# A change to a kernel

A Trainium2 kernel in Tile. Each change is traced through the code before it is run; then its result is given, and at the end why.

## The inputs

From the reference program:

~~~python
D_MODEL = 1024
BATCH = 1
SEQ = 256
DEPTH = 1
N_HEADS_A = 8
HEAD_DIM = 64
N_KV_GROUPS = 2
Q_PER_GROUP = N_HEADS_A // N_KV_GROUPS
D_ATTN = N_HEADS_A * HEAD_DIM
D_KV = N_KV_GROUPS * HEAD_DIM
CMP_BLOCK = 32
CMP_STRIDE = 16
CMP_HIDDEN = 256
SLC_BLOCK = 64
N_SELECT = 16
N_LOCAL = 2
WINDOW = 512
Q_CHUNK = 128
ATTN_SCALE = HEAD_DIM ** -0.5
NEG = -1e30
FORCE_SCORE = 1e4
D_RNN = D_MODEL
N_RNN_BLOCKS = 16
RNN_BLOCK = D_RNN // N_RNN_BLOCKS
CONV_WIDTH = 4
LRU_C = 8.0
D_FF = 4 * D_MODEL
EPS = 1e-6
IN_SIZES = (D_ATTN, D_KV, D_KV, D_KV, D_KV, D_KV, D_KV, N_HEADS_A * 3, D_RNN, D_RNN, D_MODEL, D_MODEL)
IN_SPLITS = tuple(int(v) for v in np.cumsum(IN_SIZES)[:-1])
D_IN = int(sum(IN_SIZES))
NA_HEADS = 8
NB_HEADS = 8
NB_KV_HEADS = 2
GRID_W = 64
NA_KH_MAX = 8
NA_KW = 16
WIN = 128
BLOCK = 128
ROPE_THETA = 10000.0
D_FF_2 = 2816
WIDTH_A = NA_HEADS * HEAD_DIM
WIDTH_BQ = NB_HEADS * HEAD_DIM
WIDTH_BKV = NB_KV_HEADS * HEAD_DIM
_drawn_inputs = setup_inputs
def setup_inputs(seed=0):
    out = dict(first_inputs(seed))
    for name, value in second_inputs(seed + 1).items():
        if name != "x":
            out[name + "_2"] = value
    return out
def setup_inputs(seed=0):
    import zlib
    import numpy as np
    out = dict(_drawn_inputs(seed))
    spreads = {}
    factors = {'norm1_w': 6.506,
     'cmp_pos_k': 8.0,
     'cmp_pos_v': 3.28,
     'conv_b': 3.733,
     'lru_b_a': 8.0,
     'lru_b_i': 8.0,
     'norm2_w': 2.992,
     'ffn1_norm_2': 6.591,
     'mix_norm_2': 8.0,
     'na_rpb_2': 6.469,
     'sink_logit_2': 8.0,
     'ffn2_norm_2': 7.382,
     'final_norm_2': 2.737}
    for name, (base, spread) in spreads.items():
        noise = np.random.default_rng([zlib.crc32(name.encode()), seed]).standard_normal(out[name].shape)
        drawn = base * np.exp(spread * noise) if base else spread * noise
        out[name] = __import__('jax').numpy.asarray(drawn.astype(out[name].dtype))
    for name, factor in factors.items():
        out[name] = (out[name] * factor).astype(out[name].dtype)
    return out
~~~

## The kernel

This version passes the check below. Parts that the changes do not touch are left out, as marked.

~~~python
import numpy as np
import concourse.bacc as bacc
import concourse.bass as bass
import concourse.tile as tile
from concourse import mybir
from concourse.bass_utils import run_bass_kernel_spmd
F32 = mybir.dt.float32
F32R = mybir.dt.float32r
AF = mybir.ActivationFunctionType
ALU = mybir.AluOpType
AX = mybir.AxisListType
P = 128
T = 256
# ... lines 14 to 21 left out
class Plan:
# ... lines 23 to 26 left out
    def add(self, key, name, rows, cols):
# ... lines 28 to 56 left out
def _constants():
# ... lines 58 to 60 left out
    causal = np.zeros((P, 384))
# ... lines 62 to 71 left out
    band = np.abs(q[:, :, None] - np.arange(T)[None, None, :]) <= 128
# ... lines 73 to 100 left out
def _vectors(a):
    parts = [_cols(a["norm1_w"][0])]
# ... lines 103 to 106 left out
    first = np.ascontiguousarray(np.concatenate(parts, 1))
    parts = []
# ... lines 109 to 129 left out
class Prog:
    def __init__(self, nc, tc, ctx_pools, d, dbg=None):
        self.nc, self.tc, self.d, self.dbg = nc, tc, d, dbg
        self.pools = ctx_pools
# ... lines 134 to 137 left out
        for key, name, rows, cols in blocks:
            self.plan.add(key, name, rows, cols)
        self.steps.append((fn, [b[0] for b in blocks]))
# ... lines 141 to 194 left out
    def table(self, group, **kw):
        ins = self.nc.scalar.activation(**kw)
        if not self.groups or self.groups[-1][0] != group:
            self.groups.append((group, []))
        if len(self.groups) > 1:
            for before in self.groups[-2][1]:
                self.behind(ins, before)
        self.groups[-1][1].append(ins)
        return ins
    def ps(self, tag, name):
        return self.pools[tag].tile([P, 512], F32, tag=tag, name=name)
    def big(self, name, dt=F32, shape=(P, 8, T)):
        return self.pools["big"].tile(list(shape), dt, tag="big", name=name)
    def tmp(self, name, dt=F32, n=512, tag="tmp"):
        return self.pools["tmp"].tile([P, n], dt, tag=tag, name=name)
    def small(self, shape, name, dt=F32):
        return self.pools["sm"].tile(list(shape), dt, tag="sm" + str(int(np.prod(shape[1:]))), name=name)
    def mm3(self, out, wh, wl, xh, xl, start, stop, wside=True):
# ... lines 213 to 217 left out
        for r, (a, b) in enumerate(seq):
            mm(out, a, b, start=start and r == 0, stop=stop and r == 2, skip_group_check=True)
    def split2(self, hi, lo, src, scale=1.0):
        nc = self.nc
        if isinstance(scale, float) and scale == 1.0:
            nc.scalar.activation(out=hi, in_=src, func=AF.Copy)
            nc.vector.tensor_tensor(out=lo, in0=src, in1=hi.bitcast(F32), op=ALU.subtract)
        else:
            nc.scalar.activation(out=hi, in_=src, func=AF.Copy, scale=scale)
            nc.vector.scalar_tensor_tensor(out=lo, in0=src, scalar=scale, in1=hi.bitcast(F32), op0=ALU.mult, op1=ALU.subtract)
    def fm(self, tag, name, nk, npair, x, evac, rows=None, cols=None, lead=2, hold=2, after=None, pool="g"):
# ... lines 229 to 231 left out
        def part(p, k0, k1):
            blocks = [((tag, k, n), name, rows(k), cols(n)) for k in range(k0, k1) for n in (2 * p, 2 * p + 1)]
            def fn():
                if k0 == 0:
                    st[p] = self.ps(pool, f"{tag}_{p}")
                b = st[p]
                for k in range(k0, k1):
# ... lines 239 to 242 left out
                if k1 == nk:
# ... lines 244 to 262 left out
def build(nc, tc, d, out, es, dbg=None):
    pools = {}
    def pool(name, bufs, space=None):
        kw = {"space": space} if space is not None else {}
        pools[name] = es.enter_context(tc.tile_pool(name=name, bufs=bufs, **kw))
    pool("raw", 3)
    pool("whi", 5)
    pool("wlo", 5)
# ... lines 271 to 276 stand in the diff
    PS = bass.MemoryType.PSUM
    pool("g", 3, PS)
    pool("s", 2, PS)
    pool("t", 2, PS)
    pool("o", 1, PS)
    G = Prog(nc, tc, pools, d, dbg)
    one = pools["one"]
    V = {}
    S = {}
    def keep(name, shape, dt=F32):
        t = one.tile(list(shape), dt, tag=name, name=name)
        S[name] = t
        return t
# ... lines 290 to 292 left out
    def constants(key, names):
        n = sum(CONST[k].shape[1] for k in names)
        t = one.tile([P, n], F32, tag="cst", name=key)
        o = 0
        for k in names:
            w = CONST[k].shape[1]
            S[k] = t[:, o:o + w]
            o += w
        return nc.sync.dma_start(out=t, in_=d[key])
    def both(name, shape, n=None):
# ... lines 303 to 309 stand in the diff
            nc.tensor.matmul(hb, hot[:, :P], hot, start=True, stop=True)
        warm = G.small((P, 1), "warm")
        nc.vector.memset(warm, 1.0)
        nc.scalar.activation(out=warm, in_=warm, func=AF.Sigmoid)
        ones = keep("ones", (P, 2))
        nc.vector.memset(ones, 1.0)
        nc.vector.memset(keep("mhalf", (P, 2)), -0.5)
        res = G.big("res")
        S["res"] = res
        vec = keep("vec", (P, NVEC))
# ... lines 320 to 326 left out
        vec2 = keep("vec2", (P, NVEC2))
# ... lines 328 to 334 left out
        S["u0h"], S["u0l"] = G.big("u0h", F32R), G.big("u0l", F32R)
        for k in range(8):
            G.split2(S["u0h"][:, k, :], S["u0l"][:, k, :], res[:, k, :], V["norm1"][:, k:k + 1])
    def rstd_of(ss, name, n=2, add=EPS):
        v = G.small((P, n), "v_" + name)
        nc.vector.tensor_scalar(out=v, in0=ss, scalar1=1.0 / D, scalar2=add, op0=ALU.mult, op1=ALU.add)
        r = G.small((P, n), "rs_" + name)
        nc.gpsimd.tensor_tensor(out=r, in0=v, in1=S["mhalf"][:, :n], op=ALU.pow)
# ... lines 343 to 349 stand in the diff
        if scale is None:
            nc.scalar.activation(out=dst, in_=src, func=AF.Square)
        else:
            for k in range(2):
                nc.scalar.activation(out=dst[:, k * T:(k + 1) * T], in_=src[:, k * T:(k + 1) * T], func=AF.Square,
                                     scale=scale[:, k:k + 1])
        if p:
            nc.vector.tensor_tensor(out=S[key], in0=S[key], in1=dst, op=ALU.add)
    def sumsq_cols(keys):
        b = G.ps("t", "ssq_" + keys[0])
        v = b[:, :len(keys) * 4].rearrange("p (a i c) -> p a i c", a=len(keys), i=2)
        for a, key in enumerate(keys):
            nc.vector.tensor_tensor(out=S[key][:, :T], in0=S[key][:, :T], in1=S[key][:, T:], op=ALU.add)
            for i in range(2):
                nc.tensor.matmul(v[:, a, i, :], S[key][:, i * P:(i + 1) * P], S["ones"], start=True, stop=True)
        return v
    def bcast(col, name):
        b = G.ps("t", "bc_" + name)
        for i in range(2):
            nc.tensor.transpose(b[:, i * P:(i + 1) * P], col[:, i:i + 1].to_broadcast([P, P]), S["ident"])
        r = one.tile([P, T], F32, tag="rb_" + name[:1], name="rb_" + name)
        nc.scalar.activation(out=r, in_=b[:, :T], func=AF.Copy)
# ... lines 372 to 374 left out
    def pair(t, p):
        return t[:, 2 * p:2 * p + 2, :]
    def v2(b):
        return b.rearrange("p (k t) -> p k t", k=2)
    def norm_in(key, wkey, acc):
        def nxt(p):
            if p == 0:
                S[key + "h"] = G.big(key + "h", F32R)
                S[key + "l"] = G.big(key + "l", F32R)
            for k in (2 * p, 2 * p + 1):
                G.split2(S[key + "h"][:, k, :], S[key + "l"][:, k, :], S["res"][:, k, :], V[wkey][:, k:k + 1])
            sumsq_acc(acc, p, pair(S["res"], p).rearrange("p k t -> p (k t)"))
# ... lines 387 to 390 left out
    def norm_chain(v, name):
        ss = G.small((P, 2), "ssc" + name)
# ... lines 393 to 395 left out
        S["rb" + name] = bcast(r, name)
    G.step(setup)
    xu = lambda k: (S["u0h"][:, k, :], S["u0l"][:, k, :])
    def norm0():
        G.split_to(5)
        G.load_to(4)
# ... lines 402 to 408 stand in the diff
            if p:
                nc.vector.tensor_tensor(out=S["acc1"], in0=S["acc1"], in1=sq, op=ALU.add)
        norm_fin("acc1", "A")
    def ev_kcvc(p, b):
        S["kcvc"] = b
    def kcvc_fin():
        b = S["kcvc"]
        kv = G.tmp("kv_sb")
        nc.vector.tensor_tensor(out=v2(kv), in0=v2(b), in1=two(S["rbA"]), op=ALU.mult)
        S["cmpA"] = G.big("cmpA", shape=(P, 4, 512))
        src = S["cmpA"][:, 0:2, :].rearrange("p g (k t) -> p g k t", k=2)
        S["cmp_src"] = src
        kv3 = kv.rearrange("p (k t) -> p k t", k=2)
# ... lines 422 to 441 stand in the diff
        G.behind(nc.sync.dma_start(out=S["vec2"], in_=d["vec2"]), G.raw_ins[6])
# ... lines 443 to 448 stand in the diff
        gts = keep("gates", (P, 2, 24))
        hc = G.small((P, 2), "halfcol")
        nc.vector.tensor_scalar(out=hc, in0=S["colA"], scalar1=0.5, scalar2=None, op0=ALU.mult)
        banks = [G.ps("g", f"vg{i}") for i in range(2)]
        for k in range(8):
            wh, wl = G.wt(("vg", k))
            for i in range(2):
                sl = slice(i * P, (i + 1) * P)
                G.mm3(banks[i][:, :280], wh, wl, S["u0h"][:, k, sl], S["u0l"][:, k, sl], k == 0, k == 7, wside=False)
        for i in range(2):
            for br in range(2):
                h, l = (S[key][:, i, br].rearrange("p (u c) -> p u c", u=3)[:, 0:3:2, :] for key in ("vh", "vl"))
                src = banks[i][:, br * P:(br + 1) * P].rearrange("p (g c) -> p g c", g=2)
# ... lines 462 to 467 stand in the diff
        G.plan.close()
    def cmp_x():
        t = G.big("cmpB", F32R, (P, 2, 16, 64))
        S["cxs"] = t
        for kv in range(2):
            h, l = (t[:, kv, :, 32 * a:32 * a + 32].rearrange("p j (g n) -> p g j n", g=2) for a in range(2))
            src = S["cmp_src"][:, :, kv, :].rearrange("p g (n j e) -> p g j n e", n=16, j=8)[:, :, :, :, 0]
            for a in range(2):
                sl = slice(8 * a, 8 * a + 8)
                for g in range(2):
                    G.split2(h[:, g, sl, 0:15], l[:, g, sl, 0:15], src[:, g, :, a:a + 15])
            pos = V["pos"][:, kv, None, :, None].to_broadcast([P, 2, 16, 1])
            G.split2(h[:, :, :, 15:16], l[:, :, :, 15:16], pos)
    def cmp_w1(q):
        kv, j0 = q // 4, 4 * (q % 4)
        def fn():
            if q == 0:
                S["cmph"] = G.ps("t", "cmph")
            b = S["cmph"][:, kv * T:(kv + 1) * T]
            for j in range(j0, j0 + 4):
                w = G.wt(("cw1", kv, j))
                for r in range(2):
                    nc.tensor.matmul(b[:64, :], S["cxs"][:, kv, j, :], w[r], start=j == 0 and r == 0, stop=j == 15 and r == 1,
                                     skip_group_check=True)
            if q == 7:
                hs = G.tmp("cmp_hs")
# ... lines 494 to 496 left out
    def cmp_hT():
        b = G.ps("t", "cmphT")
# ... lines 499 to 503 left out
        hid = keep("cmp_hid", (P, 2, 2, 32))
        b3 = b[:, 0:128].rearrange("p (a c) -> p a c", a=4)
        nc.vector.tensor_copy(hid.rearrange("p a b c -> p (a b) c"), b3)
        pos = S["cmp_hid"].rearrange("p a b c -> p (a b) c")[:, :, 15:16]
        h3 = hid.rearrange("p a b (g n) -> p (a b) g n", g=2)
        for g in range(2):
            nc.vector.tensor_tensor(out=h3[:, :, g, 0:15], in0=h3[:, :, g, 0:15], in1=pos.to_broadcast([P, 4, 15]), op=ALU.add)
    def cmp_fin():
        hid = S["cmp_hid"]
        u = G.tmp("cmp_u")[:, 0:128].rearrange("p (a b c) -> p a b c", a=2, b=2)
        nc.vector.scalar_tensor_tensor(out=u, in0=hid, scalar=0.044715, in1=hid, op0=ALU.mult, op1=ALU.mult)
        nc.vector.scalar_tensor_tensor(out=u, in0=u, scalar=1.0, in1=hid, op0=ALU.add, op1=ALU.mult)
        nc.scalar.activation(out=u, in_=u, func=AF.Tanh, scale=float(np.sqrt(2.0 / np.pi)))
        nc.vector.scalar_tensor_tensor(out=hid, in0=u, scalar=1.0, in1=hid, op0=ALU.add, op1=ALU.mult)
    def cmp_w2():
        hid = S["cmp_hid"]
        rep = G.tmp("cmp_rep")[:, :256].rearrange("p (h r c) -> p h r c", h=2, r=4)
        nc.vector.tensor_copy(rep, hid[:, 1, :, None, :].to_broadcast([P, 2, 4, 32]))
        b = G.ps("t", "cmpo")
        for ht in range(2):
            nc.tensor.matmul(b[:, 0:32], V["w2k"][:, ht, :], hid[:, 0, ht, :], start=ht == 0, stop=ht == 1)
# ... lines 525 to 533 stand in the diff
        t = one.tile([P, 1536], F32R, tag="side", name="vc_parts")
        S["vch"], S["vcl"] = t[:, 0:512], t[:, 512:1024]
        G.split2(S["vch"], S["vcl"], vc, 0.5)
    def gate_cols(j=None):
        g5 = S["gates"].rearrange("p i (s j b) -> p i s j b", s=2, j=4)
        return g5
    def cmp_attn():
# ... lines 541 to 552 stand in the diff
        nc.vector.tensor_tensor(out=t3, in0=t3, in1=mx[:, :, None].to_broadcast([P, 16, 16]), op=ALU.subtract)
        G.table("exp", out=t, in_=t, func=AF.Exp)
        nc.vector.tensor_tensor(out=t, in0=t, in1=S["cmp_ok"], op=ALU.mult)
        sm = G.small((P, 16), "cmpsum")
        nc.vector.tensor_reduce(out=sm, in_=t3, axis=AX.X, op=ALU.add)
        nc.vector.tensor_scalar(out=sm, in0=sm, scalar1=1e-20, scalar2=None, op0=ALU.max)
        rc = G.small((P, 16), "cmprc")
        nc.vector.reciprocal(rc, sm)
        f = G.small((P, 16), "cmpf")
        for i in range(2):
            nc.vector.tensor_tensor(out=f[:, 8 * i:8 * i + 8].rearrange("p (j s) -> p j s", j=4),
                                    in0=rc[:, 8 * i:8 * i + 8].rearrange("p (j s) -> p j s", j=4),
                                    in1=S["gates"][:, i, :].rearrange("p (s j b) -> p j s b", s=2, j=4)[:, :, :, 0], op=ALU.mult)
        nc.vector.tensor_tensor(out=t3, in0=t3, in1=f[:, :, None].to_broadcast([P, 16, 16]), op=ALU.mult)
        pt = G.ps("t", "cmppt")
# ... lines 568 to 585 stand in the diff
            o = slice(i * T, i * T + T)
            for s in range(2):
                nc.tensor.matmul(bs[s][:, o], q(s, i), kh(s), start=True, stop=False, skip_group_check=True)
# ... lines 589 to 637 stand in the diff
            res.append((h, l))
        return res
    def pv(o, pts, v, causal, start, stop):
        for kb in range(2):
            c0, c1 = (0, T) if kb == 0 else (T, 384 if causal else 512)
            q0 = P if (causal and kb) else 0
            for s in range(2):
# ... lines 645 to 674 stand in the diff
            nc.tensor.matmul(o, a[:, j * P:(j + 1) * P], x, start=False, stop=False, skip_group_check=True)
    def nsa_pv(br, j):
        vs = (S["vh"], S["vl"])
        if br == 0 and j % 2 == 0:
            S["o1"] = G.ps("o", f"o1_{j}")
# ... lines 680 to 686 stand in the diff
        pr = keep("rp", (P, 4, 8))
        cc, ta, tb, tc_ = (pr[:, i, :] for i in range(4))
        nc.gpsimd.tensor_scalar(out=ta, in0=V["lam"], scalar1=-1.0, scalar2=None, op0=ALU.mult)
        nc.vector.tensor_tensor(out=tb, in0=ta, in1=V["lam"], op=ALU.min)
        G.table("sigmoid", out=tc_, in_=tb, func=AF.Sigmoid, scale=-1.0)
        G.table("sigmoid", out=tb, in_=tb, func=AF.Sigmoid)
        nc.vector.reciprocal(tc_, tc_)
        nc.gpsimd.tensor_tensor(out=tb, in0=tb, in1=tc_, op=ALU.mult)
        w = G.small((P, 8), "sp_w")
        z = G.small((P, 8), "sp_z")
        z2 = G.small((P, 8), "sp_z2")
        nc.gpsimd.tensor_scalar(out=w, in0=tb, scalar1=2.0, scalar2=None, op0=ALU.add)
# ... lines 699 to 702 left out
        for k in (17, 15, 13, 11, 9, 7, 5, 3, 1):
            nc.gpsimd.tensor_scalar(out=w, in0=w, scalar1=1.0 / k, scalar2=None, op0=ALU.add)
# ... lines 705 to 707 left out
        nc.gpsimd.tensor_tensor(out=cc, in0=w, in1=ta, op=ALU.add)
        S["cc"] = cc
    def ev_xr(p, b):
        if p == 0:
            S["xc"] = G.big("xc")
        xc = S["xc"]
        t2 = G.tmp(f"xr{p}")
        nc.vector.tensor_tensor(out=v2(t2), in0=v2(b), in1=two(S["rbA"]), op=ALU.mult)
        x2 = v2(t2)
        for tt in range(2):
            t = 2 * p + tt
            nc.scalar.activation(out=xc[:, t, :], in_=x2[:, tt, :], func=AF.Identity, scale=V["conv3"][:, t:t + 1],
                                 bias=V["conv_b"][:, t:t + 1])
            for s in range(1, 4):
                nc.vector.scalar_tensor_tensor(out=xc[:, t, s:], in0=x2[:, tt, :T - s], scalar=V[f"conv{3 - s}"][:, t:t + 1],
                                               in1=xc[:, t, s:], op0=ALU.mult, op1=ALU.add)
        if p == 0:
            S["xch"], S["xcl"] = G.big("xc_hi", F32R), G.big("xc_lo", F32R)
        G.split2(pair(S["xch"], p), pair(S["xcl"], p), pair(xc, p))
    def lru(p):
        def fn():
            if p == 0:
                S["ra"], S["rt"] = G.big("ra"), G.big("rt")
            for t in (2 * p, 2 * p + 1):
                b = G.ps("s", f"lru{t}")
# ... lines 733 to 735 left out
                G.table("sigmoid", out=S["ra"][:, t, :], in_=b[:, :T], func=AF.Sigmoid, bias=V["b_a"][:, t:t + 1])
                ig = G.tmp(f"ig{t}")
                G.table("sigmoid", out=ig[:, :T], in_=b[:, T:], func=AF.Sigmoid, bias=V["b_i"][:, t:t + 1])
                nc.scalar.activation(out=S["rt"][:, t, :], in_=S["ra"][:, t, :], func=AF.Tanh, scale=S["cc"][:, t:t + 1])
# ... lines 740 to 742 left out
    def ev_gr(p, b):
        if p == 0:
            S["rg"] = G.big("rg")
        nc.vector.tensor_tensor(out=pair(S["rg"], p), in0=v2(b), in1=two(S["rbA"]), op=ALU.mult)
    def rnn_exp():
        for p in range(4):
            for t in (2 * p, 2 * p + 1):
                G.table("exp", out=S["ra"][:, t, :], in_=S["ra"][:, t, :], func=AF.Exp, scale=S["cc"][:, t:t + 1])
            sq = G.tmp(f"asq{p}")
            nc.scalar.activation(out=v2(sq), in_=pair(S["ra"], p), func=AF.Square)
            nc.vector.scalar_tensor_tensor(out=pair(S["rt"], p), in0=v2(sq), scalar=1.0, in1=pair(S["rt"], p), op0=ALU.add,
                                           op1=ALU.mult)
    def rnn_sqrt():
        for h in range(2):
            sl = slice(4 * h, 4 * h + 4)
            G.table("sqrt", out=S["rt"][:, sl, :], in_=S["rt"][:, sl, :], func=AF.Sqrt, scale=-1.0)
    def rnn_bt():
        for p in range(4):
            nc.vector.tensor_tensor(out=pair(S["xc"], p), in0=pair(S["xc"], p), in1=pair(S["rt"], p), op=ALU.mult)
    def rnn_gelu():
        for h in range(2):
            sl = slice(4 * h, 4 * h + 4)
            G.table("gelu", out=S["rg"][:, sl, :], in_=S["rg"][:, sl, :], func=AF.Gelu_apprx_tanh)
    def rnn_scan(p):
        sl = slice(2 * p, 2 * p + 2)
        if p == 0:
            S["rnh"] = G.big("rnn_hi", F32R)
            S["rnl"] = G.big("rnn_lo", F32R)
        for t in (2 * p, 2 * p + 1):
            nc.vector.tensor_tensor_scan(S["xc"][:, t, :], S["ra"][:, t, :], S["xc"][:, t, :], 0.0, ALU.mult, ALU.add)
        nc.vector.tensor_tensor(out=S["rg"][:, sl, :], in0=S["xc"][:, sl, :], in1=S["rg"][:, sl, :], op=ALU.mult)
        G.split2(S["rnh"][:, sl, :], S["rnl"][:, sl, :], S["rg"][:, sl, :])
    def ev_tanh(key):
        def ev(p, b):
            if p == 0:
                S[key] = G.big(key)
            t = pair(S[key], p)
# ... lines 780 to 794 stand in the diff
        G.step(lambda: nsa_T(br, j))
        if br:
            G.step(lambda: nsa_cmp_pv(j))
        G.step(lambda: nsa_pv(br, j))
        if br:
            G.step(lambda: nsa_out(j))
    def fm1(tag, cols, p, ev, pool="g"):
# ... lines 802 to 804 left out
        def fn():
            b = G.ps(pool, f"{tag}{p}")
# ... lines 807 to 813 left out
    ga, gb = ev_tanh("tga"), ev_tanh("tgb")
# ... lines 815 to 818 left out
    def merge(tag, wa, wb, ka, kb, xa, xb, rows_a, rows_b):
        done = []
        def mm(p, sfx, nk, x, key):
            b = G.ps("g", f"{tag}{sfx}{p}")
# ... lines 823 to 827 left out
            t = pair(S[key], p)
            nc.vector.scalar_tensor_tensor(out=t, in0=t, scalar=1.0, in1=v2(b), op0=ALU.add, op1=ALU.mult)
        def fin(p):
            if tag + "h" not in S:
                S[tag + "h"] = G.big(tag + "h", F32R)
                S[tag + "l"] = G.big(tag + "l", F32R)
            t = pair(S["tga"], p)
            nc.vector.tensor_tensor(out=t, in0=t, in1=pair(S["tgb"], p), op=ALU.add)
            G.split2(pair(S[tag + "h"], p), pair(S[tag + "l"], p), t)
        def branch(p, sfx):
            w, nk, x, rows = ((wa, ka, xa, rows_a), (wb, kb, xb, rows_b))[sfx == "b"]
# ... lines 839 to 842 left out
            done.append(p)
        return branch
    m1 = merge("m1", "w_up_attn", "w_up_rnn", 4, 8, lambda k: (S["aoh"][:, k, :], S["aol"][:, k, :]),
               lambda k: (S["rnh"][:, k, :], S["rnl"][:, k, :]), paired, plain)
    PARTS_1 = {
# ... lines 848 to 850 left out
        "xr": lambda p: fm1("xr", 1304, p, ev_xr), "ga": lambda p: fm1("ga", 3352, p, ga), "gr": lambda p: fm1("gr", 2328, p, ev_gr),
        "gb": lambda p: fm1("gb", 4376, p, gb), "cw": cmp_w1, "lru": lru, "scan": lambda p: G.step(lambda: rnn_scan(p)),
        "ma": lambda p: m1(p, "a"), "mb": lambda p: m1(p, "b"), "at": lambda n: [take() for _ in range(n)]}
    STEPS_1 = {"norm": norm0, "kv_fin": kcvc_fin, "cst": set_consts, "prep": rnn_prep, "cmp_x": cmp_x, "cmp_hT": cmp_hT, "cmp_fin": cmp_fin, "cmp_w2": cmp_w2, "cmp_attn": cmp_attn,
               "exp": rnn_exp, "sqrt": rnn_sqrt, "bt": rnn_bt, "gelu": rnn_gelu}
# ... lines 856 to 884 left out
        def part(p, k0, k1, post=None):
# ... lines 886 to 938 left out
        def part(p, k0, k1, side, post=None):
# ... lines 940 to 1018 left out
    def ev_ka(p, b):
# ... lines 1020 to 1026 left out
        put_k(lambda s: S["kah"][:, s, 2 * p:2 * p + 2, :], S["kal"][p], v2(t))
    def rope_tile(name, b, scale):
        t = G.tmp("rt" + name)[:, :T]
        nc.scalar.activation(out=t, in_=b, func=AF.Copy, scale=scale)
        rb = G.ps("t", "rot" + name)
        nc.tensor.matmul(rb[:, :T], S["rot"], t, start=True, stop=True)
        u = G.tmp("ru" + name)[:, :T]
        nc.vector.tensor_tensor(out=u, in0=rb[:, :T], in1=S["cossin"][:, 1, :], op=ALU.mult)
        nc.vector.tensor_tensor(out=t, in0=t, in1=S["cossin"][:, 0, :], op=ALU.mult)
        nc.vector.tensor_tensor(out=t, in0=t, in1=u, op=ALU.add)
        return t
    def ev_qb(p, b):
        if p == 0:
            S["qb"] = G.big("qb", F32R, (P, 2, 4, T))
        for k in range(2):
            j = 2 * p + k
            put_q(lambda s: S["qb"][:, s, j, :], rope_tile(f"q{j}", b[:, k * T:(k + 1) * T], 0.125))
    def z2(tag, c, p, ev, cols=None, ks=(0, 8), post=None):
        cols = cols or (lambda n: [(c + n * P, P)])
        k0, k1 = ks
        def fn():
            if k0 == 0:
                S[tag, p] = G.ps("g", f"{tag}{p}")
            b = S[tag, p]
            for k in range(k0, k1):
# ... lines 1052 to 1055 left out
            if k1 == 8:
                if post:
                    post()
                ev(p, b)
        G.step(fn, [((tag, k, n), W2, [(k * P, P)], cols(n)) for k in range(k0, k1) for n in (2 * p, 2 * p + 1)])
    def va():
# ... lines 1062 to 1068 left out
        banks = [[G.ps(("g", "s")[c], f"va{i}{c}") for c in range(2)] for i in range(2)]
        for k in range(8):
            xh, xl = x3(k)
            for c in range(2):
                wh, wl = G.wt(("va", k, c))
                for i in range(2):
                    sl = slice(i * P, (i + 1) * P)
                    G.mm3(banks[i][c][:, :320], wh, wl, xh[:, sl], xl[:, sl], k == 0, k == 7, wside=False)
        for i in range(2):
            col = S["colA"][:, i:i + 1]
            b0, b1 = (banks[i][c][:, :320].rearrange("p (h c) -> p h c", c=64) for c in range(2))
            for u, j0, nh, src in ((0, 0, 3, b0[:, 0:5:2]), (1, 0, 2, b0[:, 1:5:2]), (1, 2, 2, b1[:, 0:3:2]), (0, 3, 1, b1[:, 1:2])):
                h, l = (S[key][:, i, j0:j0 + nh, 128 * u:128 * u + 64] for key in ("vah", "val"))
                G.split2(h, l, src, col)
            h, l = (S[key][:, i].rearrange("p (u c) -> p u c", u=3)[:, 0:3:2, :] for key in ("vbh", "vbl"))
            G.split2(h, l, b1[:, 3:5], col)
    def kb():
        bk = G.ps("g", "kb")
        for k in range(8):
            xh, xl = x3(k)
# ... lines 1089 to 1098 stand in the diff
            nm = G.small((P, 4), "nm" + nm_)
            nc.vector.tensor_scalar(out=nm, in0=mx, scalar1=-1.0, scalar2=None, op0=ALU.mult)
            def fin(sm):
                f = G.small((P, 4), "f" + nm_)
# ... lines 1103 to 1109 stand in the diff
        sk = S["sink"].rearrange("p (s j) -> p s j", s=2)[:, :, j:j + 1].to_broadcast([P, 2, 2])
        def post(mx):
            m3 = mx.rearrange("p (s i) -> p s i", s=2)
            nc.vector.tensor_tensor(out=m3, in0=m3, in1=sk, op=ALU.max)
            nm = G.small((P, 4), "nm" + nm_)
            nc.vector.tensor_scalar(out=nm, in0=mx, scalar1=-1.0, scalar2=None, op0=ALU.mult)
            es = G.small((P, 4), "es" + nm_)
            nc.vector.tensor_tensor(out=es.rearrange("p (s i) -> p s i", s=2), in0=nm.rearrange("p (s i) -> p s i", s=2), in1=sk,
                                    op=ALU.add)
            nc.scalar.activation(out=es, in_=es, func=AF.Exp)
            def fin(sm):
                nc.vector.tensor_tensor(out=es, in0=es, in1=sm, op=ALU.add)
                f = G.small((P, 4), "f" + nm_)
# ... lines 1123 to 1132 stand in the diff
        if kind == "a":
            vs = (S["vah"], S["val"])
            pv(o, pts, lambda a, s, kb: vs[a][:, kb, j, 64 * s:64 * s + 128], False, True, True)
        else:
            vs = (S["vbh"], S["vbl"])
            pv(o, pts, lambda a, s, kb: vs[a][:, kb, 64 * s:64 * s + 128], False, True, True)
        if j == 0:
            S[f"y{kind}h"], S[f"y{kind}l"] = both("y" + kind, (4, T))
        if j % 2 == 1:
            G.split2(pair(S[f"y{kind}h"], j // 2), pair(S[f"y{kind}l"], j // 2), v2(S["o2"]))
    def ev_g2(key):
        def ev(p, b):
            if p == 0:
                S[key] = G.big(key + "2")
            t = pair(S[key], p)
            nc.vector.scalar_tensor_tensor(out=t, in0=v2(b), scalar=0.5, in1=two(S["rbA"]), op0=ALU.mult, op1=ALU.mult)
# ... lines 1149 to 1152 left out
    for n_, u_ in enumerate(attn2):
        queue2.append(("s", u_))
        if n_:
            queue2.append(("t", attn2[n_ - 1]))
    queue2.append(("t", attn2[-1]))
    def take2():
        kind, (br, j) = queue2.pop(0)
        if kind == "s":
            G.step(lambda: (na_scores if br == "a" else gq_scores)(j))
        else:
            G.step(lambda: b2_tail(br, j))
# ... lines 1164 to 1166 left out
    PARTS_2 = {
        "qs": lambda p: z2("qa", 0, p, ev_qa, ks=(0, 6)), "qe": lambda p: z2("qa", 0, p, ev_qa, ks=(6, 8), post=None if p else mix_fin),
        "ka": lambda p: z2("ka", 512, p, ev_ka),
        "qb": lambda p: z2("qb", 1536, p, ev_qb, lambda n: [(1536 + n * 64, 64), (1792 + n * 64, 64)]),
        "ga": lambda p: z2("ga2", 2304, p, g2a), "gb": lambda p: z2("gb2", 3328, p, g2b),
        "ma": lambda p: m2(p, "a"), "mb": lambda p: m2(p, "b"), "at": lambda n: [take2() for _ in range(n)]}
    STEPS_2 = {
        "va": (va, [(("va", k, c), W2, [(k * P, P)], ([(1024, 320)], [(1344, 192), (2176, 128)])[c]) for k in range(8) for c in range(2)]),
        "kb": (kb, [(("kb", k), W2, [(k * P, P)], [(2048, 128)]) for k in range(8)])}
# ... lines 1176 to 1182 left out
    out_proj("wo2", "w_out_2", xof("m2"), 0.5, norm_in("u4", "ffn2", "acc1"))
    def to_tok():
        ht = G.big("h_tok", shape=(P, 2, D))
        S["htok"] = ht
        fw = G.big("fw", shape=(P, D))
        S["fw"] = fw
        nc.gpsimd.dma_start(out=fw, in_=d["rows"][0, 8:8 + D].partition_broadcast(P))
        for i in range(2):
            for hh in range(2):
                b = G.ps("t", f"htok{i}{hh}")
# ... lines 1193 to 1199 left out
    def last(hh, k0, k1):
        c0, w = PARTS[hh]
        end = k1 == 22
        def fn():
# ... lines 1204 to 1208 left out
            for k, i in ([(k, i) for i in range(2) for k in range(k0, k1)] if end else [(k, i) for k in range(k0, k1) for i in range(2)]):
                wh, wl = ws[k] if end else G.wt(("ld", hh, k))
                sl = slice(i * P, (i + 1) * P)
# ... lines 1212 to 1240 left out
        for k0, k1 in ((0, 2), (2, 6), (6, 10), (10, 14), (14, 18), (18, 22)):
            last(hh, k0, k1)
    return G, S
def run_steps(G, dump=None):
# ... lines 1245 to 1252 left out
    def dram(name, shape, kind="ExternalInput"):
        return nc.dram_tensor(name, shape, F32, kind=kind).ap()
# ... lines 1255 to 1286 left out
~~~

## The check

Each version is built for the chip and then run in the instruction-level simulator with its race detector on. The run must end, and the outputs must be finite and agree with the reference within bounds. A version can fail by a data race, a semaphore race, a deadlock, NaN or inf, wrong values, a read of memory that it has not written, or a refusal by the build. The simulator fills memory that was never written with NaN and refuses most reads of bytes that still belong to an earlier tile. Tile gives a tile its slot at its first write; tiles of one tag take their slots in the order in which the code first writes them, while other ready work may be reordered; a deadlock over slots is found when the kernel is built.

## Change 1, to the kernel above

~~~diff
--- before.py
+++ after.py
@@ -271,6 +271,7 @@
     pool("big", 12)
     pool("tmp", 3)
     pool("att", 2)
+    pool("half", 2)
     pool("rr", 5)
     pool("one", 1)
     pool("sm", 4)
@@ -303,7 +304,7 @@
         t = G.big(name, F32R, (P, 2) + tuple(shape))
         return t[:, 0], t[:, 1]
     def setup():
-        hot = keep("hot", (P, 512))
+        hot = G.tmp("hot")
         nc.vector.memset(hot, 1.0)
         hb = G.ps("t", "hot")
         for _ in range(3):
@@ -343,7 +344,7 @@
         return r
     def sumsq_acc(key, p, src, scale=None):
         if p == 0:
-            S[key] = pools["att"].tile([P, 512], F32, tag="att", name=key)
+            S[key] = pools["half"].tile([P, 512], F32, tag="half", name=key)
             dst = S[key]
         else:
             dst = G.tmp(f"{key}_{p}")
@@ -402,7 +403,7 @@
         G.behind(nc.sync.dma_start(out=keep("ident", (P, P)), in_=d["ident"]), G.raw_ins[4])
         for p in range(4):
             if p == 0:
-                S["acc1"] = pools["att"].tile([P, 512], F32, tag="att", name="acc1")
+                S["acc1"] = pools["half"].tile([P, 512], F32, tag="half", name="acc1")
             sq = G.tmp(f"sq{p}") if p else S["acc1"]
             ins = nc.scalar.activation(out=v2(sq), in_=pair(S["res"], p), func=AF.Square)
             G.behind(ins, G.hi_ins[5])
@@ -422,20 +423,32 @@
         for g in range(2):
             nc.gpsimd.dma_start(out=src[0:64, g], in_=kv3[64 * g:64 * g + 64])
             nc.gpsimd.dma_start(out=src[64:128, g, :, 0:T - 1], in_=kv3[64 * g:64 * g + 64, :, 1:T])
+    HALF = (slice(0, 64), slice(64, 128))
+    def put_q(q, t):
+        for s in range(2):
+            own, other = HALF[s], HALF[1 - s]
+            nc.scalar.activation(out=q(s)[own], in_=t[own], func=AF.Copy)
+            nc.vector.tensor_tensor(out=q(s)[other], in0=t[own], in1=q(s)[own].bitcast(F32), op=ALU.subtract)
+    def put_k(kh, kl, t):
+        for s in range(2):
+            own, other = HALF[s], HALF[1 - s]
+            nc.scalar.activation(out=kh(s)[own], in_=t[own], func=AF.Copy)
+            nc.scalar.activation(out=kh(s)[other], in_=t[own], func=AF.Copy)
+            nc.vector.tensor_tensor(out=kl[own], in0=t[own], in1=kh(s)[own].bitcast(F32), op=ALU.subtract)
     def ev_q(p, b):
         if p == 0:
-            S["qh"], S["ql"] = both("q_1", (4, T))
+            S["q"] = G.big("q_1", F32R, (P, 2, 4, T))
         t = G.tmp(f"q{p}")
         nc.vector.scalar_tensor_tensor(out=v2(t), in0=v2(b), scalar=0.125, in1=two(S["rbA"]), op0=ALU.mult, op1=ALU.mult)
-        G.split2(pair(S["qh"], p), pair(S["ql"], p), v2(t))
+        put_q(lambda s: S["q"][:, s, 2 * p:2 * p + 2, :], v2(t))
     def ev_k(p, b):
         t = G.big("k_1", F32R, (P, 2048))
-        S["kh"], S["kl"] = (t[:, 512 * a:512 * a + 512].rearrange("p (b t) -> p b t", b=2) for a in range(2))
-        S["pch"], S["pcl"] = t[:, 1024:1280], t[:, 1280:1536]
-        S["kch"], S["kcl"] = t[:, 1536:1568], t[:, 1568:1600]
+        S["kh"] = t[:, 0:1024].rearrange("p (s b t) -> p s b t", s=2, b=2)
+        S["kl"] = t[:, 1024:1536].rearrange("p (b t) -> p b t", b=2)
+        S["pch"], S["pcl"] = t[:, 1536:1792], t[:, 1792:2048]
         t = G.tmp("k_sb")
         nc.vector.tensor_tensor(out=v2(t), in0=v2(b), in1=two(S["rbA"]), op=ALU.mult)
-        G.split2(S["kh"], S["kl"], v2(t))
+        put_k(lambda s: S["kh"][:, s], S["kl"], v2(t))
     W1 = "w_in"
     def set_consts():
         G.load_to(6)
@@ -443,6 +456,7 @@
         G.behind(constants("cst1", CONST_1), G.raw_ins[6])
     def vg():
         t = G.big("v_1", F32R, (P, 2048))
+        S["kc"] = t[:, 1536:1600].rearrange("p (s c) -> p s c", s=2)
         S["vh"], S["vl"] = (t[:, 768 * a:768 * a + 768].rearrange("p (i b c) -> p i b c", i=2, b=2) for a in range(2))
         for v in (S["vh"], S["vl"]):
             nc.gpsimd.memset(v[:, :, :, 64:128].bitcast(F32), 0.0)
@@ -462,6 +476,12 @@
                 G.split2(h, l, src, S["colA"][:, i:i + 1])
             nc.scalar.activation(out=gts[:, i, :], in_=banks[i][:, 256:280], func=AF.Tanh, scale=hc[:, i:i + 1])
         nc.vector.tensor_scalar(out=gts, in0=gts, scalar1=1.0, scalar2=0.5, op0=ALU.add, op1=ALU.mult)
+        S["gA"], S["gB"] = keep("gateA", (P, 4, 6)), keep("gateB", (P, 4, 2))
+        g = gts.rearrange("p i (s j b) -> p i j s b", s=2, j=4)
+        ga = S["gA"].rearrange("p j (s e) -> p j s e", s=2)
+        for e, i, br in ((0, 0, 1), (1, 0, 2), (2, 1, 1)):
+            nc.gpsimd.tensor_copy(ga[:, :, :, e], g[:, i, :, :, br])
+        nc.gpsimd.tensor_copy(S["gB"], g[:, 1, :, :, 2])
     def vg_step():
         G.plan.close()
         G.step(vg, [(("vg", k), W1, [(k * P, P)], [(896, P), (1152, 152)]) for k in range(8)])
@@ -525,9 +545,10 @@
         for ht in range(2):
             nc.tensor.matmul(b[:, 64:128], rep[:, ht].rearrange("p r c -> p (r c)"), V["w2v"][:, ht, :],
                              start=ht == 0, stop=ht == 1, skip_group_check=True)
-        kc = G.small((P, 32), "kc")
-        nc.vector.tensor_tensor(out=kc, in0=b[:, 0:32], in1=S["kcmask"], op=ALU.mult)
-        G.split2(S["kch"], S["kcl"], kc, 0.5)
+        kc = b[:, 0:32].rearrange("p (s n) -> p s n", s=2)
+        kl = G.small((P, 32), "kcl").rearrange("p (s n) -> p s n", s=2)
+        G.split2(S["kc"][:, :, 0:16], kl, kc, 0.5)
+        nc.vector.tensor_tensor(out=S["kc"][:, :, 16:32], in0=kl, in1=S["kcmask"].rearrange("p (s n) -> p s n", s=2), op=ALU.mult)
         vc = G.tmp("vc")
         nc.vector.tensor_tensor(out=vc.rearrange("p (s c) -> p s c", s=8), in0=b[:, None, 64:128].to_broadcast([P, 8, 64]),
                                 in1=S["vcmask"][:, :, None].to_broadcast([P, 8, 64]), op=ALU.mult)
@@ -541,12 +562,16 @@
         b = G.ps("s", "cmps")
         for i in range(2):
             for j in range(4):
-                o = i * 128 + j * 32
-                sl = slice(i * P, (i + 1) * P)
-                for r, (a, c) in enumerate(((S["qh"], S["kch"]), (S["ql"], S["kch"]), (S["qh"], S["kcl"]))):
-                    nc.tensor.matmul(b[:, o:o + 32], a[:, j, sl], c, start=r == 0, stop=r == 2, skip_group_check=True)
+                for s in range(2):
+                    o = i * 256 + j * 64 + s * 32
+                    nc.tensor.matmul(b[:, o:o + 32], S["q"][:, s, j, i * P:(i + 1) * P], S["kc"][:, s, :], start=True, stop=True,
+                                     skip_group_check=True)
         t = G.tmp("cmpt", n=256)
-        nc.vector.tensor_tensor(out=t, in0=b[:, 0:256], in1=S["cmp_add"], op=ALU.add)
+        b3 = b.rearrange("p (a u n) -> p a u n", u=2, n=16)
+        nc.vector.tensor_tensor(out=t.rearrange("p (a n) -> p a n", n=16), in0=b3[:, :, 0, :],
+                                in1=S["cmp_add"].rearrange("p (a n) -> p a n", n=16), op=ALU.add)
+        nc.vector.tensor_tensor(out=t.rearrange("p (a n) -> p a n", n=16), in0=t.rearrange("p (a n) -> p a n", n=16),
+                                in1=b3[:, :, 1, :], op=ALU.add)
         t3 = t.rearrange("p (a n) -> p a n", n=16)
         mx = G.small((P, 16), "cmpm")
         nc.vector.tensor_reduce(out=mx, in_=t3, axis=AX.X, op=ALU.max)
@@ -568,18 +593,6 @@
         for i in range(2):
             nc.tensor.transpose(pt[:, i * P:(i + 1) * P], t[:, i * P:(i + 1) * P], S["ident"])
         G.split2(S["pch"], S["pcl"], pt[:, :T])
-    HALF = (slice(0, 64), slice(64, 128))
-    def put_q(q, t):
-        for s in range(2):
-            own, other = HALF[s], HALF[1 - s]
-            nc.scalar.activation(out=q(s)[own], in_=t[own], func=AF.Copy)
-            nc.vector.tensor_tensor(out=q(s)[other], in0=t[own], in1=q(s)[own].bitcast(F32), op=ALU.subtract)
-    def put_k(kh, kl, t):
-        for s in range(2):
-            own, other = HALF[s], HALF[1 - s]
-            nc.scalar.activation(out=kh(s)[own], in_=t[own], func=AF.Copy)
-            nc.scalar.activation(out=kh(s)[other], in_=t[own], func=AF.Copy)
-            nc.vector.tensor_tensor(out=kl[own], in0=t[own], in1=kh(s)[own].bitcast(F32), op=ALU.subtract)
     def scores2(name, q, kh, kl):
         bs = [G.ps("s", f"S{name}{s}") for s in range(2)]
         for i in range(2):
@@ -589,49 +602,27 @@
             for s in range(2):
                 nc.tensor.matmul(bs[s][:, o], q(s, i)[HALF[s]], kl[HALF[s]], start=False, stop=True, skip_group_check=True)
         return bs
-    def scores(name, q, k, ncol):
-        bs = [G.ps("s", f"S{name}{s}") for s in range(2)]
-        for i, (o, k0, k1) in enumerate(ncol):
-            for r, (a, c) in enumerate(((0, 0), (1, 0), (0, 1))):
-                for s in range(2):
-                    nc.tensor.matmul(bs[s][:, o:o + k1 - k0], q(a, s, i), k(c, s, k0, k1), start=r == 0, stop=r == 2,
-                                     skip_group_check=True)
-        return bs
-    def softmax(name, bs, ncol, mask, post):
-        t = pools["att"].tile([P, 2, 512], F32, tag="att", name="att" + name)
-        mx = G.small((P, 4), "mx" + name)
-        for s in range(2):
-            for i, (o, k0, k1) in enumerate(ncol):
-                w = k1 - k0
-                nc.vector.tensor_tensor_reduce(out=t[:, s, o:o + w], in0=bs[s][:, o:o + w], in1=mask(s, i, w), scale=1.0,
-                                               scalar=-3e38, op0=ALU.add, op1=ALU.max, accum_out=mx[:, 2 * s + i:2 * s + i + 1])
+    def softmax(name, segs, post):
+        n = len(segs)
+        mx = G.small((P, n), "mx" + name)
+        for c, (t, b, mask) in enumerate(segs):
+            nc.vector.tensor_tensor_reduce(out=t, in0=b, in1=mask, scale=1.0, scalar=-3e38, op0=ALU.add, op1=ALU.max,
+                                           accum_out=mx[:, c:c + 1])
         nm, fin = post(mx)
-        sm = G.small((P, 4), "sm" + name)
-        for s in range(2):
-            for i, (o, k0, k1) in enumerate(ncol):
-                w = k1 - k0
-                c = 2 * s + i
-                G.table("exp", out=t[:, s, o:o + w], in_=t[:, s, o:o + w], func=AF.Exp, bias=nm[:, c:c + 1],
-                        accum_out=sm[:, c:c + 1])
+        sm = G.small((P, n), "sm" + name)
+        for c, (t, b, mask) in enumerate(segs):
+            G.table("exp", out=t, in_=t, func=AF.Exp, bias=nm[:, c:c + 1], accum_out=sm[:, c:c + 1])
         f = fin(sm)
-        for s in range(2):
-            for i, (o, k0, k1) in enumerate(ncol):
-                w = k1 - k0
-                c = 2 * s + i
-                nc.vector.tensor_scalar(out=t[:, s, o:o + w], in0=t[:, s, o:o + w], scalar1=f[:, c:c + 1], scalar2=None,
-                                        op0=ALU.mult)
-        return t
-    def probs_T(name, t, ncol):
+        for c, (t, b, mask) in enumerate(segs):
+            nc.vector.tensor_scalar(out=t, in0=t, scalar1=f[:, c:c + 1], scalar2=None, op0=ALU.mult)
+    def probs_T(name, tiles):
         res = []
         for s in range(2):
             pt = G.ps("t", f"pt{name}{s}")
-            n = 0
-            for kb in range(2):
-                for i, (o, k0, k1) in enumerate(ncol):
-                    if kb * P >= k1:
-                        continue
-                    nc.tensor.transpose(pt[:, n:n + P], t[:, s, o + kb * P:o + (kb + 1) * P], S["ident"])
-                    n += P
+            ts = tiles(s)
+            n = len(ts) * P
+            for e, t in enumerate(ts):
+                nc.tensor.transpose(pt[:, e * P:(e + 1) * P], t, S["ident"])
             h = pools["rr"].tile([P, 512], F32R, tag="rr", name=f"pth{name}{s}")
             l = pools["rr"].tile([P, 512], F32R, tag="rr", name=f"ptl{name}{s}")
             G.split2(h[:, :n], l[:, :n], pt[:, :n])
@@ -645,30 +636,50 @@
                 for r, (a, x) in enumerate(((0, 0), (1, 0), (0, 1))):
                     nc.tensor.matmul(o[:, q0:T], v(a, s, kb), pts[s][x][:, c0:c1], start=start and kb + s + r == 0,
                                      stop=stop and kb + s == 2 and r == 2, skip_group_check=True)
-    CAUSAL = ((0, 0, 128), (128, 0, 256))
-    FULL = ((0, 0, 256), (256, 0, 256))
-    def nsa_scores(br, j):
-        nm_ = f"n{br}{j}"
-        qs = (S["qh"], S["ql"])
-        ks = (S["kh"], S["kl"])
-        bs = scores(nm_, lambda a, s, i: qs[a][64 * s:64 * s + 64, j, i * P:(i + 1) * P],
-                    lambda a, s, k0, k1: ks[a][64 * s:64 * s + 64, br, k0:k1], CAUSAL)
+    def nsa_scores(u, j):
+        nm_ = f"n{u}{j}"
+        kh, kl, n = S["kh"], S["kl"], 3 if u == 0 else 1
+        qs = lambda s, i: S["q"][:, s, j, i * P:(i + 1) * P]
+        bs = [G.ps("s", f"S{nm_}{s}") for s in range(2)]
+        if u == 0:
+            parts = [(lambda s: bs[s][:, 0:T], 0, lambda k: k[:, :, 0:P]), (lambda s: bs[s][:, T:2 * T], 1, lambda k: k[:, 0, :])]
+        else:
+            parts = [(lambda s: bs[s][:, 0:T], 1, lambda k: k[:, 1, :])]
+        for o, i, keys in parts:
+            for s in range(2):
+                nc.tensor.matmul(o(s), qs(s, i), keys(kh[:, s]), start=True, stop=False, skip_group_check=True)
+            for s in range(2):
+                nc.tensor.matmul(o(s), qs(s, i)[HALF[s]], keys(kl)[HALF[s]], start=False, stop=True, skip_group_check=True)
+        first, second = S["causal"][:, 0:P], S["causal"][:, P:3 * P]
+        if u == 0:
+            t = pools["att"].tile([P, 2, 512], F32, tag="att", name="att" + nm_)
+            segs = [(t[:, s, o:o + w], bs[s][:, o:o + w], m) for s in range(2)
+                    for o, w, m in ((0, P, first), (P, P, first), (T, T, second))]
+            g = S["gA"][:, j]
+        else:
+            t = pools["half"].tile([P, 2, T], F32, tag="half", name="att" + nm_)
+            segs = [(t[:, s], bs[s][:, 0:T], second) for s in range(2)]
+            g = S["gB"][:, j]
         def post(mx):
-            nm = G.small((P, 4), "nm" + nm_)
+            nm = G.small((P, 2 * n), "nm" + nm_)
             nc.vector.tensor_scalar(out=nm, in0=mx, scalar1=-1.0, scalar2=None, op0=ALU.mult)
             def fin(sm):
                 nc.vector.tensor_scalar(out=sm, in0=sm, scalar1=1e-20, scalar2=None, op0=ALU.max)
-                f = G.small((P, 4), "f" + nm_)
+                f = G.small((P, 2 * n), "f" + nm_)
                 nc.vector.reciprocal(f, sm)
-                g = S["gates"].rearrange("p i (s j b) -> p s i j b", s=2, j=4)[:, :, :, j, br + 1]
-                nc.vector.tensor_tensor(out=f.rearrange("p (s i) -> p s i", s=2), in0=f.rearrange("p (s i) -> p s i", s=2),
-                                        in1=g, op=ALU.mult)
+                nc.vector.tensor_tensor(out=f, in0=f, in1=g, op=ALU.mult)
                 return f
             return nm, fin
-        t = softmax(nm_, bs, CAUSAL, lambda s, i, w: S["causal"][:, 0:128] if i == 0 else S["causal"][:, 128:384], post)
-        S["at" + nm_] = t
+        softmax(nm_, segs, post)
+        S[f"at{u}{j}"] = t
     def nsa_T(br, j):
-        S[f"pt{br}{j}"] = probs_T(f"n{br}{j}", S[f"atn{br}{j}"], CAUSAL)
+        a = S[f"at0{j}"]
+        if br == 0:
+            tiles = lambda s: [a[:, s, 0:P], a[:, s, T:T + P], a[:, s, T + P:2 * T]]
+        else:
+            w = S[f"at1{j}"]
+            tiles = lambda s: [a[:, s, P:T], w[:, s, 0:P], w[:, s, P:T]]
+        S[f"pt{br}{j}"] = probs_T(f"n{br}{j}", tiles)
     def nsa_cmp_pv(j):
         o = S["o1"][:, (j % 2) * T:(j % 2) * T + T]
         for a, x in ((S["vch"], S["pch"]), (S["vcl"], S["pch"]), (S["vch"], S["pcl"])):
@@ -680,7 +691,7 @@
         o = S["o1"][:, (j % 2) * T:(j % 2) * T + T]
         pv(o, S[f"pt{br}{j}"], lambda a, s, kb: vs[a][:, kb, br, 64 * s:64 * s + 128], True, br == 0, br == 1)
     def nsa_out(j):
-        S["aoh"], S["aol"] = S["qh"], S["ql"]
+        S["aoh"], S["aol"] = S["q"][:, 0], S["q"][:, 1]
         if j % 2 == 1:
             G.split2(pair(S["aoh"], j // 2), pair(S["aol"], j // 2), v2(S["o1"]))
     def rnn_prep():
@@ -780,15 +791,15 @@
             nc.vector.tensor_tensor(out=t, in0=v2(b), in1=two(S["rbA"]), op=ALU.mult)
             nc.scalar.activation(out=t, in_=t, func=AF.Tanh, scale=0.5)
         return ev
-    attn = [(br, j) for j in range(4) for br in range(2)]
     queue = []
-    for n_, u_ in enumerate(attn):
-        queue.append(("s", u_))
-        if n_:
-            queue.append(("t", attn[n_ - 1]))
-    queue.append(("t", attn[-1]))
+    for j_ in range(4):
+        queue.append(("s", 0, j_))
+        if j_:
+            queue.append(("t", 1, j_ - 1))
+        queue += [("s", 1, j_), ("t", 0, j_)]
+    queue.append(("t", 1, 3))
     def take():
-        kind, (br, j) = queue.pop(0)
+        kind, br, j = queue.pop(0)
         if kind == "s":
             G.step(lambda: nsa_scores(br, j))
             return
@@ -1089,10 +1100,14 @@
             wh, wl = G.wt(("kb", k))
             G.mm3(bk[:, :T], wh, wl, xh, xl, k == 0, k == 7)
         put_k(lambda s: S["kbh"][:, s, :], S["kbl"], rope_tile("k", bk[:, :T], 1.0))
+    def full_softmax(name, bs, mask, post):
+        t = pools["att"].tile([P, 2, 512], F32, tag="att", name="att" + name)
+        softmax(name, [(t[:, s, i * T:i * T + T], bs[s][:, i * T:i * T + T], mask(s, i)) for s in range(2) for i in range(2)], post)
+        return t
     def na_scores(j):
         nm_ = f"a{j}"
         bs = scores2(nm_, lambda s, i: S["qa"][:, s, j, i * P:(i + 1) * P], lambda s: S["kah"][:, s, j, :], S["kal"][j // 2][:, j % 2, :])
-        def mask(s, i, w):
+        def mask(s, i):
             e = 2 if i == 0 else 0
             return S["nab"][j // 2][:, 2 * (j % 2) + s, e:e + 4, :].rearrange("p e j -> p (e j)")
         def post(mx):
@@ -1103,7 +1118,7 @@
                 nc.vector.reciprocal(f, sm)
                 return f
             return nm, fin
-        S["at" + nm_] = softmax(nm_, bs, FULL, mask, post)
+        S["at" + nm_] = full_softmax(nm_, bs, mask, post)
     def gq_scores(j):
         nm_ = f"b{j}"
         bs = scores2(nm_, lambda s, i: S["qb"][:, s, j, i * P:(i + 1) * P], lambda s: S["kbh"][:, s, :], S["kbl"])
@@ -1123,10 +1138,11 @@
                 nc.vector.reciprocal(f, es)
                 return f
             return nm, fin
-        S["at" + nm_] = softmax(nm_, bs, FULL, lambda s, i, w: S["band"][:, i * T:(i + 1) * T], post)
+        S["at" + nm_] = full_softmax(nm_, bs, lambda s, i: S["band"][:, i * T:(i + 1) * T], post)
     def b2_tail(kind, j):
         nm_ = f"{kind}{j}"
-        pts = probs_T(nm_, S["at" + nm_], FULL)
+        t = S["at" + nm_]
+        pts = probs_T(nm_, lambda s: [t[:, s, i * T + kb * P:i * T + (kb + 1) * P] for kb in range(2) for i in range(2)])
         if j % 2 == 0:
             S["o2"] = G.ps("o", f"o2_{nm_}")
         o = S["o2"][:, (j % 2) * T:(j % 2) * T + T]
~~~

### Trace

1. The diff in order.
   - Pool `half` (2 slots) is added; `hot` moves from `one` to tag `tmp`; `acc1` and the other `sumsq_acc` tiles move from `att` to `half`.
   - `put_q`/`put_k` move up. `ev_q` fills one tile `q_1` of (P,2,4,T). `ev_k` re-cuts `k_1`. `kc` goes to `v_1[:, 1536:1600]`.
   - `vg` makes `gateA`, `gateB`.
   - `cmp_w2` and `cmp_attn` use a stacked hi/lo `kc`.
   - `softmax` takes a segment list, and `probs_T` a list of tiles.
   - `nsa_scores` regroups work: unit 0 has three segments per head, unit 1 one. `nsa_T` picks pieces; `nsa_out` reuses `q`; the queue is rewritten; `na_scores`, `gq_scores`, `b2_tail` are adapted.

2. Does the stacked query give the same product? `put_q` writes `q(s)[own]` as the rounded value and `q(s)[other]` as `t[own] - hi`. For s=0, rows 0–63 hold hi and rows 64–127 hold lo. Both SBUF inputs of the subtract start at `own`, so they share a quadrant and the Trainium skill's hang rule for differing quadrants does not apply. `put_k` puts hi in both halves and `kl` in `own`. The 128-row product gives qhi·khi + qlo·khi, and the 64-row one adds qhi·klo. These are the three terms of the removed loop. Every row of `q` is written: p=0 covers j 0–1, p=1 covers j 2–3, each for both s.

3. Layout of `k_1`: `kh` 0–1023 (2·2·256), `kl` 1024–1535, `pch` 1536–1791, `pcl` 1792–2047. No overlap, and 2048 is the tile. In `v_1`, `vh`/`vl` take 0–1535, with `kc` at 1536–1599. The zeroing covers columns inside `vh`/`vl` only. Does `vg` come before `cmp_w2`, which now needs `S["kc"]`? The step list is left out; nothing printed contradicts that order.

4. `cmp_w2`: `kc = b[:, 0:32]` is PSUM, s·16+n. `split2` has ScalarE write hi = 0.5·src in `kc[:, :, 0:16]`; VectorE then takes PSUM `src` and SBUF hi, one PSUM tensor input, which is legal. Then `kl·kcmask` goes to columns 16–31. Previously the mask was applied before the split, so that each group's 16 columns were live in one half only. That use implies the unmasked bank has the group's key in both halves. Now hi is unmasked, as the lo rows of `q` need, and lo is masked to the owning half. The sum is qhi·khi + qlo·khi in columns 0–15 and qhi·klo in 16–31, since the mask kills qlo·klo. The constant's content is left out; its earlier role is consistent with 0/1.

5. `cmp_attn` offsets `o = i*256 + j*64 + s*32`: first 0, middle (1,0,0) 256, last 256+192+32 = 480, ending at 512, exactly one bank. The view `(a u n)` has a = 8i+2j+s; `cmp_add` used i·128 + j·32 + s·16, so the same a. Each matmul is start and stop on its own columns. The start flag clears bits over the bank, not data, as the Trainium skill states, so completed columns survive. Each of the two adds has one PSUM input. Both column halves are written before being read.

6. `nsa_scores`, u=0: part 0 writes columns 0–255 with `k[:, :, 0:P]`, that is branch 0 keys 0–127, then branch 1 keys 0–127, queries i=0. Part 1 writes 256–511 with branch 0, i=1, all 256 keys. Part 1's start clears bits after part 0's accumulation is finished in that bank, and PE matmuls complete in program order, so nothing is lost. The moving operand there is [P,2,128] against a [P,256] output. Is that legal? The counts agree at 256, within 512, and dim 0 alone carries partitions; later dims are element steps. No printed line requires equal rank. u=1 fills only columns 0–255, and only those are read.

7. Segments and gates. u=0 order per s: (slc,i0), (win,i0), (slc,i1). `gA` e: `(0,0,1)` is i0 br 1, `(1,0,2)` is i0 br 2, `(2,1,1)` is i1 br 1. Column s·3+e equals segment c. `gB` is i=1 br 2, per s. `mx`, `sm`, `f` have 6 or 2 columns, matching `n=len(segs)`. The copies run on GpSimd between SBUF tiles. Masks: 128 columns for i0, 256 for i1, as before.

8. `nsa_T` against `pv`. `pv` with causal reads columns 0–255 for kb 0 (i0, i1) and 256–383 for kb 1 (i1). br 0: a[0:P], a[T:T+P], a[T+P:2T] are exactly that. br 1: a[P:T], w[0:P], w[P:T] likewise. For the full case, the `b2_tail` list is kb outer, i inner, offset i·256+kb·128, the order removed from `probs_T`.

9. Could slots lock? The new queue is s00, s10, t00, s01, t10, s11, t01 … t13: 16 entries, the old sequence. `at0j` now lives until t1j. At s01 the live `att` tiles are at00 and at01, two slots; at02 is written after t10 freed at00 in code order. `half`: at1j is freed by t1j before s1(j+1), so one is live at a time. The sums had two `att` slots before and have two `half` slots now. Tag `sm2` for unit 1 takes mx, nm, sm, f in turn, each released by an earlier consumer.

10. `nsa_out(1)` overwrites `q[:, s, 0:2]`. Its readers, the scores for j=0,1, come earlier in the queue, and `cmp_attn` must precede `nsa_cmp_pv`; Tile tracks the write-after-read. `aoh`/`aol` keep the [P,4,T] shape. At nsa_out(3) the same holds for j 2–3.

11. Space: `half` adds 2·2048 B, `hot` returns 2048 B, and the gates add 128 B. The total cannot be formed, since widths in `raw`, `whi`, `wlo` and `one` are left out. Remaining names: `qh`, `ql`, `kch`, `kcl`, `CAUSAL`, `FULL` and `scores` have no printed user left.

12. Forecast: no fault follows from the printed lines. The riskiest new access is the split read of one probability tile by two branches, with gates by column. It is closed by the order `((0,0,1),(1,0,2),(2,1,1))` matching `segs`, and by `queue` freeing `at0j` at t1j. Residual risk is the build: the three-dimensional moving operand and about 2 KiB more SBUF.

Verdict before the run: it passes the check (chance of passing: 80 in 100).

### Result

The version passed the check.

## Why change 1 passed

A near version failed with a data race:

~~~text
PsumBankConflict: PSUM bank conflict (core 0): PE WRITE(Sn10_1169) and the earlier PE WRITE(Sn10_1169) both use PSUM bank 4, partitions 0-31, and nothing orders them: the earlier instruction is PE instruction #624 and engine PE is only synchronized with PE instructions through #585. PSUM collision: two Tensor Engine matmuls from different row tiles (stationary operands at SBUF partitions 0 and 64, tiling mode 64x128) write the same PSUM bank quadrant (partitions 0-127 and 0-127) without ordering. The PE array runs different row tiles of one tiling mode concurrently; on trn2 this is NRT error 1004 (PSUM_COLLISION) at 4 or more fp32 columns per matmul and silently wrong sums at 1-2 columns.
[cut]
~~~

From that version to this one:

~~~diff
--- before.py
+++ after.py
@@ -641,10 +641,9 @@
         kh, kl, n = S["kh"], S["kl"], 3 if u == 0 else 1
         qs = lambda s, i: S["q"][:, s, j, i * P:(i + 1) * P]
+        bs = [G.ps("s", f"S{nm_}{s}") for s in range(2)]
         if u == 0:
-            bs = [G.ps("s", f"S{nm_}{s}") for s in range(2)]
             parts = [(lambda s: bs[s][:, 0:T], 0, lambda k: k[:, :, 0:P]), (lambda s: bs[s][:, T:2 * T], 1, lambda k: k[:, 0, :])]
         else:
-            b = G.ps("s", f"S{nm_}")
-            parts = [(lambda s: b[:, s * T:s * T + T], 1, lambda k: k[:, 1, :])]
+            parts = [(lambda s: bs[s][:, 0:T], 1, lambda k: k[:, 1, :])]
         for o, i, keys in parts:
             for s in range(2):
@@ -660,5 +659,5 @@
         else:
             t = pools["half"].tile([P, 2, T], F32, tag="half", name="att" + nm_)
-            segs = [(t[:, s], b[:, s * T:s * T + T], second) for s in range(2)]
+            segs = [(t[:, s], bs[s][:, 0:T], second) for s in range(2)]
             g = S["gB"][:, j]
         def post(mx):
~~~

The place most easily broken is the low-part product in `nsa_scores`. `qs(s, i)[HALF[s]]` takes its 64 rows from partitions 0 (s=0) or 64 (s=1), so the two heads' adjacent matmuls use different row tiles. The line `bs = [G.ps("s", f"S{nm_}{s}") for s in range(2)]` gives each head its own bank for both units.

The near version gave unit 1 one bank, `b = G.ps("s", f"S{nm_}")`, with the heads at `b[:, s * T:s * T + T]`. The message names tile `Sn10` (u=1, j=0) and stationary operands at partitions 0 and 64 in mode 64x128. That fits the two `stop=True` matmuls. Disjoint columns do not help: the rule, in the message and in the Trainium skill's PSUM page, is that different row tiles may not write one bank and quadrant concurrently.

The same line prevents a second fault, which the near version's code also holds but the printed message does not report. With one bank, head 1's `start=True` would clear the written bits of head 0 across the bank, and head 0's low-part matmul would overwrite its sum. Unit 0's two column ranges in each `bs[s]` are safe: the first range finishes before the second starts, and the 64-row matmuls there share one row tile.

On a chip. No chip run of this version is shown, and a pass in the simulator leaves that open.

The trace in hindsight. The forecast was right. Step 6 came nearest: it followed the start flag in each bank and found part 0 finished before part 1. It never asked which row tiles the `HALF[s]` matmuls use or why each head needs its own bank, so the risk that the near version hit was left unexamined. Step 3 rested on the left-out step list, step 4 on the mask's left-out contents, step 11 on left-out widths, and step 6's operand rank on the absence of a printed rule. The pass settles, for the build and the simulator, the operand shape, the space, the slot order and the use of `kc`.

To carry over. When matmuls on 64-row halves are regrouped, check for each PSUM bank and quadrant that matmuls of one tiling mode from different start partitions never write it without ordering, even in disjoint columns, and that no `start=True` falls inside another open accumulation in that bank and quadrant.
